# A change to a kernel

A Trainium2 kernel in Tile. Each change is traced through the code before it is run; then its result is given, and at the end why.

## The inputs

From the reference program:

~~~python
D_MODEL = 1024
BATCH = 1
SEQ = 128
DEPTH = 2
DEC_BATCH = 1
DEC_SEQ = 256
PAST_LEN = 128
GRID_W = 64
HEAD_DIM = 64
MIX_W = D_MODEL
SGU_W = MIX_W // 4
SGU_GROUPS = SGU_W // HEAD_DIM
SGU_CHUNK = 128
DIFF_HEADS = (MIX_W // 4) // HEAD_DIM
DIFF_DV = HEAD_DIM
DIFF_DQK = HEAD_DIM // 2
DIFF_SCALE = DIFF_DQK ** -0.5
GQA_HEADS = (MIX_W // 2) // HEAD_DIM
GQA_KV_HEADS = GQA_HEADS // 4
GQA_GROUP = GQA_HEADS // GQA_KV_HEADS
GQA_SCALE = HEAD_DIM ** -0.5
IN_SIZES = (SGU_W, SGU_W, DIFF_HEADS * 2 * DIFF_DQK, DIFF_HEADS * 2 * DIFF_DQK, DIFF_HEADS * DIFF_DV, GQA_HEADS * HEAD_DIM, GQA_KV_HEADS * HEAD_DIM, GQA_KV_HEADS * HEAD_DIM)
IN_W = 2 * SGU_W + 2 * DIFF_HEADS * 2 * DIFF_DQK + DIFF_HEADS * DIFF_DV + (GQA_HEADS + 2 * GQA_KV_HEADS) * HEAD_DIM
QBLOCK = 128
ADA_CHUNKS = 6
N_KEYS = 128
N_EXPERTS = N_KEYS * N_KEYS
PEER_HEADS = 8
PEER_TOPK = 16
PEER_QDIM = 128
PEER_HALF = PEER_QDIM // 2
TOKEN_BLOCK = 128
ROPE_THETA = 10000.0
EPS = 1e-6
~~~

The reference program's inputs, by name, type and shape:

~~~text
x_prompt: float32 [1, 128, 1024]
x_sample: float32 [1, 256, 1024]
cache_diff_k: float32 [1, 2, 128, 4, 2, 32]
cache_diff_v: float32 [1, 2, 128, 4, 64]
cache_gqa_k: float32 [1, 2, 128, 2, 64]
cache_gqa_v: float32 [1, 2, 128, 2, 64]
c: float32 [1, 1024]
c_ctx: float32 [1024]
ada_w: float32 [2, 1024, 6144]
ada_b: float32 [2, 6144]
norm1_g: float32 [2, 1024]
norm2_g: float32 [2, 1024]
w_in: float32 [2, 1024, 2048]
sgu_norm_g: float32 [2, 256]
sgu_w: float32 [2, 4, 128, 128]
sgu_b: float32 [2, 4, 128]
diff_lq1: float32 [2, 32]
diff_lk1: float32 [2, 32]
diff_lq2: float32 [2, 32]
diff_lk2: float32 [2, 32]
diff_subln_g: float32 [2, 64]
gqa_qnorm_g: float32 [2, 64]
gqa_knorm_g: float32 [2, 64]
w_out: float32 [2, 1024, 1024]
peer_wq: float32 [2, 1024, 1024]
peer_subkeys: float32 [2, 2, 128, 64]
peer_u: float32 [2, 16384, 1024]
peer_v: float32 [2, 16384, 1024]
final_g: float32 [1024]
~~~

## The kernel

This version passes the check below. Parts that the changes do not touch are left out, as marked.

~~~python
import math
from contextlib import ExitStack
import concourse.bass as bass
import concourse.tile as tile
from concourse import mybir
from concourse.masks import make_identity
from concourse._compat import with_exitstack
F32 = mybir.dt.float32
BF16 = mybir.dt.bfloat16
F16 = mybir.dt.float16
F32R = mybir.dt.float32r
I32 = mybir.dt.int32
U32 = mybir.dt.uint32
AF = mybir.ActivationFunctionType
ALU = mybir.AluOpType
AX = mybir.AxisListType
D = 1024
KC = D // 128
DEPTH = 2
PAST = 128
NKEYS = 128
PH = 8
TOPK = 16
NSLOT = PH * TOPK
EPS = 1e-6
NEG = -3.0e38
DSCALE = 32 ** -0.5
GSCALE = 64 ** -0.5
GSC = 16384.0
NRAW, NHL, NG, NUG, NVG = 4, 8, 5, 2, 3
EARLY, SLOT_COST, ADA_COST, P_START, S_START, P_RATE = (24, 48), 5.0, 12.0, (-4.0, 4.0), (8.0, 100.0), 1.0
CANDS = ((0, 1, 16, 0), (1, 1, 8, 16), (2, 2, 8, 24), (4, 4, 4, 40), (8, 8, 1, 56))
NROW = 256 + 64 + 64 + 64 + 4 * 32
POFF = 20000
AFREE = 6
SPJ, SPQ = 0, 0
CN, CP, CA, CW, CQ, CT = 6.0, 2.0, 0.8, 9.0, 1.0, (2.0, 0.4, 2.0)
TICK, PTOFF = (0, 0), (1000, 0)
JOINT, JC = (0, 0), (16.0, 1.0, 5.0)
ADA0 = (30.0, 15.0, 300)
NEWT = (1, 0, 0)
EFREE = (0, 24)
AOFF, DOFF = 5000, 0
LEFT, LCOST = 0, 5.0
FIN, PFIN = (110, 110), (126, 126)
RW, RWP = 'tile', 'tile'
NA, AW, C0, AWID, PACE = (16, 16), 3.5, 0, 3, (0.42, 0.44)
SETS = ((), range(0, 16), range(0, 8), range(8, 16), range(0, 16, 2), range(0, 24, 3), range(0, 32, 4), range(0, 128, 8),
        range(0, 128, 5), range(48, 64), range(48, 64, 2), range(16, 18), range(16, 20), range(16, 24), range(16, 32, 2),
        range(48, 64, 4), range(16, 128, 6), range(16, 128, 12))
U4, V4 = (0, 0), (6, 5)
NACT = (1, 1)
PSET = ((), (1, 2, 1, 2, 2), (1, 2, 1, 3, 1), (1, 2, 2, 2, 1), (1, 1, 2, 2, 2))
ALT, TOUCH = (0, 0), (0, 0)
WR, S5, KB_, CPS, WIN, DPOS = (4, 4), (4, 6), (4, 6), 0, 0, 0
CPSETS = ((2, 3, 3), (1, 3, 4), (2, 4, 2), (1, 4, 3), (3, 3, 2))
LOFF, PLOW, PLATE, ADAS = 0, (-1, -1), 0, 0
SOFF, PS = 0, (0, 0)
GRP, DGELU, PAIR, VLATE = 4, 0, False, 0
PEV, DGB, PK = (0, 0), 2, (1, 0)
TCK = dict(schedule_with_timeline_sim=True)
HOOK = []
class Follow:
    def __init__(self, eng):
        self.eng, self.last = eng, None
    def __getattr__(self, name):
        f = getattr(self.eng, name)
        def g(*a, **k):
            self.last = f(*a, **k)
            for h in HOOK:
                h(self.last)
            return self.last
        return g
class Stream:
    def __init__(self, name, nb, row, blk0, past):
        self.name, self.nb, self.row, self.blk0, self.past = name, nb, row, blk0, past
        self.T = nb * 128
        self.NK = nb + (1 if past else 0)
        self.KT = self.NK * 128
        self.next = {}
@with_exitstack
def trunk_kernel(ctx, tc, xin, silu_c, wts, adab, ccol, crow, finalg, rope, ohc, io2, skt,
                 sgut, lkT, lv, ut, ug, vg, y, ck_d, cv_d, ck_g, cv_g):
    nc = tc.nc
    V, A, TE, SY, GP = nc.vector, nc.scalar, nc.tensor, nc.sync, nc.gpsimd
    cp = ctx.enter_context(tc.tile_pool(name="cp", bufs=1))
    pp = ctx.enter_context(tc.tile_pool(name="pp", bufs=1))
    sp = ctx.enter_context(tc.tile_pool(name="sp", bufs=2))
    gpool = ctx.enter_context(tc.tile_pool(name="gpool", bufs=1))
    sm = ctx.enter_context(tc.tile_pool(name="sm", bufs=4))
    dpool = ctx.enter_context(tc.tile_pool(name="dpool", bufs=2, space=bass.MemoryType.DRAM))
    V, TE, A, GP = Follow(V), Follow(TE), Follow(A), Follow(GP)
    cur = {}
    def bank(name, st=None):
        if st is not None and name + st.name in cur["tags"]:
            name += st.name
        tag, n = cur["tags"][name]
        return cur["psum"].tile([128, 512], F32, tag=tag, name=name, bufs=n)
    def psum_phase(es, name, tags):
        cur["psum"] = es.enter_context(tc.tile_pool(name=name, bufs=1, space=bass.MemoryType.PSUM, reuse_waits=RWP))
        cur["tags"] = {n: (t, k) for t, (k, names) in tags.items() for n in names}
    def evac(out, in_, scale=1.0):
        A.activation(out, in_, AF.Copy, scale=scale)
    ident = cp.tile([128, 128], F32, name="ident")
    make_identity(nc, ident)
    mhalf = cp.tile([128, 16], F32, name="mhalf")
    GP.memset(mhalf, -0.5)
    sT = cp.tile([128, KC, 32], F32, name="sT")
    SY.dma_start(sT, silu_c)
    A.activation(sT, sT, AF.Silu)
    rows16 = cp.tile([128, 2, 16, 16], F16, name="rows16")
    A.dma_start(rows16, ohc)
    c15 = cp.tile([128, NSLOT], U32, name="c15")
    GP.memset(c15, 15)
    c1 = cp.tile([128, 8], U32, name="c1")
    GP.memset(c1, 1)
    ropet = cp.tile([128, 2, 96], F32, name="ropet")
    A.dma_start(ropet, rope)
    P = Stream("p", 1, 0, 0, False)
    S = Stream("s", 2, 1, 1, True)
    P.x = [xin[0]]
    S.x = [xin[1], xin[2]]
    def rstd_of(ss, n, width, newton=False):
        r = sm.tile([128, 8], F32, name="rstd")
        r = r[:, 0:width]
        V.tensor_scalar(r, ss, 1.0 / n, EPS, op0=ALU.mult, op1=ALU.add)
        if newton:
            i, t = sm.tile([128, 8], U32, name="rsqi")[:, 0:width], sm.tile([128, 8], F32, name="rsqt")[:, 0:width]
# ... lines 129 to 138 left out
    def transposes(cols, st=None):
        pt = bank("pt", st)
        for i, c in enumerate(cols):
            TE.transpose(pt[:, i * 128:(i + 1) * 128], c, ident)
        return pt
    class Layer:
        pass
    def new_layer(l):
        L = Layer()
        L.l, L.have = l, set()
        L.lam_init = 0.8 - 0.6 * math.exp(-0.3 * l)
        L.modT = sp.tile([128, 4, KC, 2], F32, name="modT")
        L.cc = sp.tile([128, 20], F32, name="cc")
        A.dma_start(L.cc, ccol[l])
        L.grow = dpool.tile([2, 2, 128, 128], F32, name="grow")
        return L
    def ada_chunk(L, j, pieces):
        which, half = divmod(j, 2)
        L.have.add(j)
        ab = sm.tile([128, 128], F32, name="ab", bufs=2)
        A.dma_start(ab, adab[L.l, j])
        ps = bank("pada")
# ... lines 161 to 167 left out
        row = sm.tile([128, 128], F32, name="row", bufs=2)
        V.tensor_tensor(row, ps[:, 0:128], ab, op=ALU.add)
        if which in (2, 5):
# ... lines 171 to 173 left out
        pv = pt[:, 0:128].rearrange("p (q r) -> p q r", r=32)[:, :, 0:2]
# ... lines 175 to 181 left out
    def gate_half(L, which, half, row, gb):
        src = L.grow[which, half].rearrange("(q r) c -> q r c", r=32)[:, row, :]
        A.dma_start(gb.rearrange("p (q c) -> p q c", q=4), src[None].to_broadcast([128, 4, 128]))
    def gate_rows(L, which, row, gb):
        src = L.grow[which].rearrange("h (q r) c -> h q r c", r=32)[:, :, row, :]
        A.dma_start(gb.rearrange("p (h q c) -> p h q c", h=2, q=4), src[None].to_broadcast([128, 2, 4, 128]))
    class Retrieval:
        LAG = GRP
        def __init__(self, l):
            self.l, self.n = l, 0
            self.dots, self.wgt = {}, {}
            self.acc = self.pe = None
            self.gelu = False
        def gather(self, table, s, name, bufs):
            t = gpool.tile([128, D], F32, name=name, bufs=bufs)
            GP.indirect_dma_start(out=t, out_offset=None, in_=table[self.l],
                                  in_offset=bass.IndirectOffsetOnAxis(ap=P.ei[:, s:s + 1], axis=0))
            return t
        def slot_u(self, s):
            t = self.gather(ug, s, "ugt", NUG)
            if s % GRP == 0:
                self.d = sm.tile([128, GRP], F32, name="dots")
            d, q = self.d, s % GRP
            V.scalar_tensor_tensor(t, t, 1.0, P.h2, op0=ALU.mult, op1=ALU.mult, accum_out=d[:, q:q + 1])
            if q == GRP - 1:
                z, gate = sm.tile([128, GRP], F32, name="gz"), P.gate[:, s + 1 - GRP:s + 1]
# ... lines 208 to 218 left out
        def slot_v(self, s):
            t = self.gather(vg, s, "vgt", NVG)
            w = self.wgt[s // GRP][:, s % GRP:s % GRP + 1]
            if self.pe:
                dg = self.pool.tile([128, 128], F32, name="dg", bufs=DGB)
# ... lines 224 to 229 left out
            if self.acc is None:
                self.acc = gpool.tile([128, D], F32, name="pacc")
# ... lines 232 to 234 left out
        def step(self):
            if self.n < NSLOT:
                self.slot_u(self.n)
            if self.LAG <= self.n < NSLOT + self.LAG:
                self.slot_v(self.n - self.LAG)
            self.n += 1
        def upto(self, n):
            while self.n < n:
                self.step()
    def chain(L, early_ada, Ln, R0):
        l = L.l
        with ExitStack() as es:
            tp = es.enter_context(tc.tile_pool(name=f"tp{l}", bufs=1, reuse_waits=RW))
# ... lines 248 to 256 left out
            def s512(st, name, w=512):
                t = tp.tile([128, 512], F32, tag="s512" + st.name, name=name, bufs=S5[0] if st is P else S5[1])
                return t[:, 0:w]
            def keysw(st, name):
                return tp.tile([128, st.KT], F32, tag="keys" + st.name, name=name, bufs=KB_[1] if st.past else KB_[0])
            def load_x(st, b, eng=SY):
                t = tp.tile([128, D], F32, tag="x" + st.name, name="x", bufs=st.nb)
                eng.dma_start(t, st.x[b])
                st.xs[b] = t
            def wpiece(i, p, st, ll=l):
                t = tp.tile([128, 1024], F32, tag="w" + st.name, name="w", bufs=WR[st.past])
                SY.dma_start(t, wts[ll, i, :, p * 1024:(p + 1) * 1024])
                return t
            def kpieces(i, st, ll=l):
                return [wpiece(i, p, st, ll).rearrange("p (k n) -> p k n", n=512) for p in range(4)]
            if TOUCH[l]:
                for tag, w, n in (("xs", 1024, 2), ("ws", 1024, 4), ("cr", NROW, 1), ("sgu", 512, 1), ("sk", 256, 1)):
                    tp.tile([128, w], F32, tag=tag, name=tag, bufs=n)
# ... lines 275 to 281 left out
            cr = tp.tile([128, NROW], F32, name="cr")
            A.dma_start(cr, crow[l].to_broadcast([128, NROW]))
            sgu = tp.tile([128, 4, 128], F32, name="sgu")
            A.dma_start(sgu, sgut[l])
            sk = tp.tile([128, 256], F32, name="sk")
            A.dma_start(sk, skt[l])
            lq = cr[:, 448:576].rearrange("p (a b d) -> p a b d", a=2, b=2)
            pr = sm.tile([128, 2, 32], F32, name="pr", bufs=1)
            V.tensor_tensor(pr, lq[:, :, 0, :], lq[:, :, 1, :], op=ALU.mult)
            sl_ = sm.tile([128, 2], F32, name="sl")
            V.tensor_reduce(sl_, pr, axis=AX.X, op=ALU.add)
            A.activation(sl_, sl_, AF.Exp)
            nlam = tp.tile([128, 1], F32, name="nlam")
            V.tensor_tensor(nlam, sl_[:, 1:2], sl_[:, 0:1], op=ALU.subtract)
            V.tensor_scalar(nlam, nlam, -L.lam_init, None, op0=ALU.add)
            subg = tp.tile([128, 64], F32, name="subg")
            V.tensor_scalar(subg, cr[:, 256:320], 1.0 - L.lam_init, None, op0=ALU.mult)
            def ada(M, js, cost, free=12):
                for j in js:
                    while j >= free and not cur["queried"]:
                        yield 3
                    ada_chunk(M, j, kpieces(j, P, M.l))
                    yield cost
            def need(*js):
                while not L.have.issuperset(js):
                    yield 1.0
            def normed_T(st, n, hT, blocks):
                yield from need(*range(6 * n, 6 * n + 4))
                for b in blocks:
                    xn = st.xs[b]
                    ss = sm.tile([128, 1], F32, name="ss")
# ... lines 313 to 328 left out
            def mm_tok(i, rows, st, name="mm"):
                ws = early_w.pop((i, st.name), None) or kpieces(i, st)
                pss = [bank(name, st) for _ in rows]
                for p in range(4):
                    for ps, (hT, b) in zip(pss, rows):
                        for kk in range(2):
                            k = 2 * p + kk
                            TE.matmul(ps, hT[:, k, b * 128:(b + 1) * 128], ws[p][:, kk, :],
                                      start=(k == 0), stop=(k == KC - 1))
                return pss
# ... lines 339 to 352 left out
            def head_rstd(st, src, n):
                sq = s512(st, "sq", n * 64)
                A.activation(sq, src, AF.Square)
                ss = sm.tile([128, 8], F32, name="ssq")
                V.tensor_reduce(ss[:, 0:n], sq.rearrange("p (h d) -> p h d", d=64), axis=AX.X, op=ALU.add)
                return rstd_of(ss[:, 0:n], 64, n, newton=NEWT[1] and st.past and n == 4)
            def qknorm(st, ps, n, gain, out):
                r = head_rstd(st, ps, n)
                ov = out.rearrange("p (h d) -> p h d", d=64)
                pv = ps.rearrange("p (h d) -> p h d", d=64)
                V.tensor_tensor(ov, pv, r[:, :, None].to_broadcast([128, n, 64]), op=ALU.mult)
                V.tensor_tensor(ov, ov, gain[:, None, :].to_broadcast([128, n, 64]), op=ALU.mult)
            def alloc_mix(st):
                n = st.name
                st.dqT = tp.tile([128, 2, st.T], F32, name=f"dqT{n}")
                st.dkT = tp.tile([128, 2, st.KT], F32, name=f"dkT{n}")
                st.gqT = tp.tile([128, 4, st.T], F32, name=f"gqT{n}")
                st.gkT = tp.tile([128, st.KT], F32, name=f"gkT{n}")
                st.v = tp.tile([128, st.NK, 384], F32, name=f"v{n}")
                st.mixT = tp.tile([128, KC, st.T], F32, name=f"mixT{n}", tag=f"mixT{n}")
                if st.past:
                    A.dma_start(st.dkT[:, :, st.T:], lkT[l, :, 0:2, :])
                    A.dma_start(st.gkT[:, st.T:], lkT[l, :, 2, :])
                    A.dma_start(st.v[:, st.nb, :], lv[l])
            def post0(st, b, ps):
# ... lines 378 to 380 left out
                ss = sm.tile([128, 1], F32, name="ss")
# ... lines 382 to 397 left out
            def post1(st, b, ps):
                dqk = s512(st, "dqk")
                if st.past:
                    rope_to(st, dqk, ps, 16, 16, b)
                else:
                    A.activation(dqk, ps, AF.Copy)
                    SY.dma_start(ck_d[l], dqk[:, 256:512])
                pt = transposes([dqk[:, i * 128:(i + 1) * 128] for i in range(4)], st)
                sl = slice(b * 128, (b + 1) * 128)
                A.activation(st.dqT[:, :, sl], pt[:, 0:256].rearrange("p (a t) -> p a t", a=2), AF.Copy, scale=DSCALE)
                V.tensor_copy(st.dkT[:, :, sl], pt[:, 256:512].rearrange("p (a t) -> p a t", a=2))
# ... lines 409 to 422 left out
            def post3(st, b, ps):
                gq = s512(st, "gq")
                qknorm(st, ps, 8, cr[:, 320:384], gq)
                if st.past:
                    gr = s512(st, "gqr")
                    rope_to(st, gr, gq, 8, 32, b)
                    gq = gr
                pt = transposes([gq[:, i * 128:(i + 1) * 128] for i in range(4)], st)
                evac(st.gqT[:, :, b * 128:(b + 1) * 128], pt.rearrange("p (a t) -> p a t", a=4), scale=GSCALE)
            def softmax_exp(st, ps, e, sums):
                nm = sm.tile([128, 1], F32, name="nm")
                V.tensor_reduce(nm, ps[:, 0:st.KT], axis=AX.X, op=ALU.max, negate=True)
                A.activation(e, ps[:, 0:st.KT], AF.Exp, bias=nm, accum_out=sums)
            def wT_of(st, w):
                pt = transposes([w[:, k * 128:(k + 1) * 128] for k in range(st.NK)], st)
                wT = keysw(st, "wT")
                evac(wT[:, 0:st.KT], pt[:, 0:st.KT])
                return wT
            def diff_head(st, b, h, po):
                sl = slice(b * 128, (b + 1) * 128)
                es_ = []
                sums = sm.tile([128, 2], F32, name="sums")
# ... lines 445 to 469 left out
            def diff_out(st, b, po):
                sl = slice(b * 128, (b + 1) * 128)
                pv = po.rearrange("p (a x y d) -> p a x y d", a=2, x=2, y=2)
                ob = s512(st, "ob", 256)
                obv = ob.rearrange("p (h d) -> p h d", h=4)
                for h in range(4):
                    A.activation(obv[:, h, :], pv[:, h // 2, h % 2, h % 2, :], AF.Copy)
                r = head_rstd(st, ob, 4)
                for h in range(4):
                    V.scalar_tensor_tensor(obv[:, h, :], obv[:, h, :], r[:, h:h + 1], subg, op0=ALU.mult, op1=ALU.mult)
                pt = transposes([ob[:, 0:128], ob[:, 128:256]], st)
                evac(st.mixT[:, 2:4, sl], pt[:, 0:256].rearrange("p (a t) -> p a t", a=2))
            def gqa_head(st, b, h, po):
# ... lines 483 to 488 left out
                sums = sm.tile([128, 2], F32, name="sums")
# ... lines 490 to 505 left out
            def attention(st, blocks):
                po = [bank("po", st) for _ in blocks]
                yield from merge([diff_head(st, b, h, po[b]) for h in range(4) for b in blocks], AWID)
                for b in blocks:
                    diff_out(st, b, po[b])
                pg = [bank("pg", st) for _ in blocks]
                yield from merge([gqa_head(st, b, h, pg[b]) for h in range(8) for b in blocks], AWID)
                for b in blocks:
                    evac(st.mixT[:, 4:8, b * 128:(b + 1) * 128], pg[b].rearrange("p (a t) -> p a t", a=4))
            def merge(gens, width):
                gens, live = list(gens), []
                while gens or live:
                    while gens and len(live) < width:
                        live.append(gens.pop(0))
                    for g in list(live):
                        cost = next(g, None)
                        if cost is None:
                            live.remove(g)
                        else:
                            yield cost
            tasks = []
            def spawn(g, at):
                tasks.append([at, len(tasks), g])
            def run_tasks():
                live = tasks
                while live:
                    t = min(live, key=lambda t: (t[0], t[1]))
                    cur["now"] = t[0]
                    cost = next(t[2], None)
                    if cost is None:
                        live.remove(t)
                    else:
                        t[0] += cost
            def wout(st, blocks):
# ... lines 540 to 552 left out
                for b in blocks:
                    xd = dpool.tile([128, D], F32, name=f"x1{st.name}{b}")
                    SY.dma_start(xd, st.xs[b])
                    st.x[b] = xd
            def peer_q(st, h2T, qT):
                if st.past and SPQ:
                    wk = split_ring()
# ... lines 560 to 575 left out
            def top16(src, sv, si, tmp):
                V.max(sv[:, 0:8], src)
                V.max_index(si[:, 0:8], sv[:, 0:8], src)
                V.match_replace(tmp, sv[:, 0:8], src, NEG)
                V.max(sv[:, 8:16], tmp)
                V.max_index(si[:, 8:16], sv[:, 8:16], tmp)
            def peer_topk(st, b, qT, gscale):
                alt = "01"[st.past if ALT[l] else st.past and b == 0]
                sv = tp.tile([128, PH, 2, 16], F32, name="sv", tag="sv" + alt)
                si = tp.tile([128, PH, 2, 16], U32, name="si", tag="si" + alt)
                ts_ = tp.tile([128, PH, 16], F32, name="ts", tag="ts" + alt)
                ti = tp.tile([128, PH, 16], U32, name="ti", tag="ti" + alt)
# ... lines 588 to 603 left out
                gate = tp.tile([128, PH, 16], F32, name="gate", tag="gate" + alt) if st.past else pp.tile([128, PH, 16], F32, name="gateP")
                V.tensor_tensor(gate, ts_, ts_[:, :, 0:1].to_broadcast([128, PH, 16]), op=ALU.subtract)
                A.activation(gate, gate, AF.Exp)
                gs = sm.tile([128, PH], F32, name="gs")
# ... lines 608 to 627 left out
                eo = tp.tile([128, 2, NSLOT], F32, name="eo", tag="eo" + alt)
# ... lines 629 to 644 left out
            R = Retrieval(l)
# ... lines 646 to 661 left out
            def split_ring():
                return pp.tile([128, 4, 1024], F32R, name="wk", tag="G4")
            def split_w(wk, n, w):
                wh, wl = wk[:, 2 * (n % 2)], wk[:, 2 * (n % 2) + 1]
                A.activation(wh, w, AF.Copy)
                V.tensor_tensor(wl, w, wh.bitcast(F32), op=ALU.subtract)
                return wh, wl
            def split_h(st):
                if st is P:
                    hi = pp.tile([128, KC, st.T], F32R, name="hhp", tag="h2")
                    lo = tp.tile([128, KC, st.T], F32R, name="hlp", tag="xp", bufs=1)
                else:
                    hi = pp.tile([128, KC, st.T], F32R, name="hh", tag="hh")
                    lo = pp.tile([128, KC, st.T], F32R, name="hl", tag="hl")
# ... lines 676 to 681 left out
                return out
            def mm_split(i, where, hl, wk, name):
                ws = early_w.pop((i, "s"), None) or kpieces(i, S)
                pss = [bank(name) for _ in where]
# ... lines 686 to 710 left out
            def head(st):
                if not st.past and R0 is not None and LEFT:
# ... lines 713 to 720 left out
                    xd = dpool.tile([128, D], F32, name="x2p")
# ... lines 722 to 731 left out
                hT = hp.tile([128, KC, st.T], F32, name=f"hT{st.name}")
                st.hT = hT
                yield from normed_T(st, 0, hT, range(st.nb))
            def rest(st):
                hp = pp if st.past else tp
                st.h2T = hp.tile([128, KC, st.T], F32, name=f"hT{st.name}")
                if st.past:
                    st.hh = pp.tile([128, KC, st.T], F32R, name="hh", tag="hh")
                    st.hl = pp.tile([128, KC, st.T], F32R, name="hl", tag="hl")
                    st.i12 = pp.tile([128, 2, st.T], F16, name="i12")
                    st.gg = pp.tile([128, 2, st.T], F16, name="gg")
# ... lines 743 to 751 left out
                qT = tp.tile([128, PH, st.T], F32, name="qT", tag="mixT" + st.name)
                yield from peer_q(st, st.h2T, qT)
                if st.past:
                    cur["queried"] = True
                    if TICK[l]:
                        tick = sm.tile([128, 1], F32, name="tick", bufs=1)
# ... lines 758 to 762 left out
                if not st.past:
                    st.h2 = pp.tile([128, D], F32, name="h2", tag="h2")
# ... lines 765 to 770 left out
                    ef = tp.tile([128, NSLOT], F32, name="ef")
                    V.scalar_tensor_tensor(ef, eo[:, 0], float(NKEYS), eo[:, 1], op0=ALU.mult, op1=ALU.add)
                    st.ei = pp.tile([128, NSLOT], I32, name="ei")
# ... lines 774 to 785 left out
            def ahead():
                for c in range(0, NA[l], 2):
                    ps = bank("mm", S)
                    for j in range(2):
                        t = tp.tile([128, 1024], F32, tag="ws", name="w", bufs=WR[1])
# ... lines 791 to 794 left out
                    if c == 0:
                        S.act = pp.tile([128, 16, S.T], F32, name="act", tag="G4")
                    A.activation(S.act[:, c:c + 2, :], ps.rearrange("p (j t) -> p j t", j=2), AF.Gelu_apprx_tanh)
                    yield AW * 2
            def lower(g, offset):
                while True:
                    with tc.high_priority(offset=-offset):
                        cost = next(g, None)
                    if cost is None:
                        return
                    yield cost
            def result(g, box):
                box.append((yield from g))
            def slower(g, rate):
                for cost in g:
                    yield cost / rate
            def early():
# ... lines 812 to 819 left out
                if R.pe is not None:
                    with tc.high_priority(offset=-POFF):
                        new = R.acc is None
                        if new:
                            R.acc = gpool.tile([128, D], F32, name="pacc")
# ... lines 825 to 839 left out
            def left():
                R0.gelu = False
                while R0.n < NSLOT + R0.LAG:
                    R0.step()
                    yield LCOST
            if R0 is not None and LEFT:
                spawn(lower(left(), LOFF), 0.0)
            if JOINT[l]:
                spawn(joint(), P_START[l])
            else:
                spawn(lower(stream(P), PLOW[l]) if PLOW[l] >= 0 else stream(P), P_START[l])
                spawn(lower(stream(S), SOFF) if SOFF >= 0 else stream(S), S_START[l])
            run_tasks()
            return R
    def experts(L, R):
        l = L.l
        last = l == DEPTH - 1
        with ExitStack() as es:
            bp = es.enter_context(tc.tile_pool(name=f"bp{l}", bufs=1, reuse_waits=RW))
            psum_phase(es, f"pb{l}", {"pG": (2, ("pG", "pada", "pt")), "pP": (2, ("pP",)), "acc": (4, ("acc",))})
            ohio = bp.tile([128, 128, 16], F16, name="ohio")
            SY.dma_start(ohio, io2)
            def raw(src):
                t = bp.tile([128, 1024], F32, tag="raw", name="raw", bufs=NRAW)
                SY.dma_start(t, src)
                return t
            def split(src):
                hi = bp.tile([128, 1024], F32R, tag="hl", name="hi", bufs=NHL)
                A.activation(hi, src, AF.Copy)
                lo = bp.tile([128, 1024], F32R, tag="hl", name="lo", bufs=NHL)
                V.tensor_tensor(lo, src, hi.bitcast(F32), op=ALU.subtract)
                return hi, lo
            G = {}
            def g_tile(i):
                tag = f"G{i % 5}"
                return (pp if tag == "G4" else bp).tile([128, 16, S.T], F32, tag=tag, name="G")
            def g_chunk(half, t0):
                if t0 == 0:
                    for e in range(4):
                        G[half * 4 + e] = g_tile(half * 4 + e)
                ts_ = slice(t0, t0 + 16)
                o2 = bp.tile([128, 128, 16], F16, tag="hl", name="o2", bufs=NHL)
                V.tensor_tensor(o2, ohio, S.i12[:, 1, None, ts_].to_broadcast([128, 128, 16]), op=ALU.is_equal)
                o1 = bp.tile([128, 64, 16], F16, tag="hl" if PAIR else "o1", name="o1", bufs=NHL if PAIR else 2)
                V.tensor_tensor(o1, ohio[:, half * 64:half * 64 + 64, :],
                                S.i12[:, 0, None, ts_].to_broadcast([128, 64, 16]), op=ALU.is_equal)
                rr = bp.tile([128, 2, 64, 16], F16, tag="hl", name="rr", bufs=NHL)
                V.tensor_tensor(rr, o1[:, None].to_broadcast([128, 2, 64, 16]),
                                S.gg[:, :, None, ts_].to_broadcast([128, 2, 64, 16]), op=ALU.mult)
                for g in range(2):
                    ps = bank("pG")
                    pv = ps.rearrange("p (t i) -> p t i", t=8)
                    for t in range(8):
                        for x in range(2):
                            TE.matmul(pv[:, t, :], o2[:, :, g * 8 + t], rr[:, x, :, g * 8 + t], start=(x == 0), stop=(x == 1))
                    for e in range(4):
                        A.activation(G[half * 4 + e][:, :, t0 + g * 8:t0 + g * 8 + 8],
                                     pv[:, :, e * 16:(e + 1) * 16].rearrange("p t i -> p i t"), AF.Copy, scale=1.0 / GSC)
            acc = [bank("acc") for _ in range(4)]
            R.gelu = DGELU
            def upass(c, u):
                if c < NA[l]:
                    act = S.act[:, c, :]
                else:
                    ps = bank("pP")
                    ops = [(x, h) for x, h in zip(u, (S.h2T,))] if len(u) == 1 else [(u[0], S.hh), (u[1], S.hh), (u[0], S.hl)]
                    n = 0
                    for k in range(KC):
                        for a, b in ops:
                            TE.matmul(ps[:, 0:S.T], a[:, k * 128:(k + 1) * 128], b[:, k, :],
                                      start=(n == 0), stop=(n == len(ops) * KC - 1))
                            n += 1
                    act = bp.tile([128, S.T], F32, name="act", bufs=2)
                    A.activation(act, ps[:, 0:S.T], AF.Gelu_apprx_tanh)
                W = bp.tile([128, S.T], F32, name="W", bufs=2)
                V.tensor_tensor(W, act, G[c // 16][:, c % 16, :], op=ALU.mult)
                if c in SETS[V4[l]]:
                    return (W,)
                wh = bp.tile([128, S.T], F32R, name="wh", bufs=2)
                A.activation(wh, W, AF.Copy)
                wl = bp.tile([128, S.T], F32R, name="wl", bufs=2)
                V.tensor_tensor(wl, W, wh.bitcast(F32), op=ALU.subtract)
                return wh, wl
            def vpass(c, w, v):
                ops = [(w[0], v[0])] if len(v) == 1 else [(w[0], v[0]), (w[0], v[1]), (w[1], v[0])]
                for tb in range(2):
                    for n, (a, b) in enumerate(ops):
                        for half in range(2):
                            TE.matmul(acc[tb * 2 + half], a[:, tb * 128:(tb + 1) * 128], b[:, half * 512:(half + 1) * 512],
                                      start=(c == 0 and n == 0), stop=(c == NKEYS - 1 and n == len(ops) - 1))
            for t0 in range(0, S.T, 16):
                g_chunk(0, t0)
            halves = (slice(0, 512), slice(512, 1024))
            def updated(x2, x, g, acc2):
                for hs, xh, gh, ah in zip(halves, x, g, acc2):
                    V.tensor_tensor(x2[:, hs], ah, gh, op=ALU.mult)
                    V.tensor_tensor(x2[:, hs], x2[:, hs], xh, op=ALU.add)
            def normed_out(st, b, x, out):
                ss = sm.tile([128, 1], F32, name="ss")
                A.activation(out, x, AF.Square, accum_out=ss)
                r = rstd_of(ss, D, 1)
                V.scalar_tensor_tensor(out, x, r, fin["fg"], op0=ALU.mult, op1=ALU.mult)
                SY.dma_start(y[st.blk0 + b], out)
            fin = {}
            def finish(c):
                late_p = not last and LEFT
                if c == FIN[l]:
                    sp, sq = (g_tile(i).rearrange("p a t -> p (a t)").rearrange("p (n d) -> p n d", d=D) for i in (8, 9))
                    for i, n in enumerate(("xs0", "xs1", "gs")):
                        fin[n] = [sq[:, i, hs] for hs in halves]
                    fin["xp0"] = [sp[:, 0, hs] for hs in halves]
                    fin["gp"] = [sp[:, 1, hs] for hs in halves]
                    fin["fg"], fin["out"] = sp[:, 2], [sp[:, 3], sp[:, 0]]
                    for st in (P, S):
                        if st is P and late_p:
                            continue
                        for b in range(st.nb):
                            for hs, t in zip(halves, fin[f"x{st.name}{b}"]):
                                A.dma_start(t, st.x[b][:, hs])
                        for half, t in enumerate(fin["g" + st.name]):
                            gate_half(L, 1, half, st.row, t)
                    if last:
                        A.dma_start(fin["fg"], finalg.to_broadcast([128, D]))
                if c == PFIN[l] and not late_p:
                    st, accs = P, [[R.acc[:, hs] for hs in halves]]
                elif c == NKEYS:
                    st, accs = S, [acc[0:2], acc[2:4]]
                else:
                    return
                if st is S:
                    t = pp.tile([128, 2, D], F32, name="x2s", tag="hh")
                    x2 = [t[:, 0], t[:, 1]]
                else:
                    x2 = [R.acc if last else pp.tile([128, D], F32, name="x2p", tag="h2")]
                for b in range(st.nb):
                    updated(x2[b], fin[f"x{st.name}{b}"], fin["g" + st.name], accs[b])
                    if last:
                        normed_out(st, b, x2[b], fin["out"][b])
                        continue
                    xd = dpool.tile([128, D], F32, name=f"x2{st.name}{b}")
                    GP.dma_start(xd, x2[b])
                    st.x[b], st.next[b] = xd, x2[b]
            def dense_loop():
                prev = []
                def load_v(c):
                    v = raw(vg[l][c * 128:(c + 1) * 128, :])
                    return (v,) if c in SETS[V4[l]] else split(v)
                def slots(c):
                    if c < C0 or 48 <= c < 64 and not WIN:
                        return
                    if WIN:
                        part = (c + 1 - C0) / (PFIN[l] - C0)
                    else:
                        part = (PACE[l] * (c + 1 - C0) / (48 - C0) if c < 48 else
                                PACE[l] + (1 - PACE[l]) * (c - 63) / (PFIN[l] - 64))
                    goal = NSLOT + R.LAG - (0 if last else LEFT)
                    with tc.issue_after(V.last.ins):
                        R.upto(min(goal, EARLY[l] + math.ceil((goal - EARLY[l]) * part)))
                for c in range(NKEYS + 1):
                    if c < NKEYS:
                        u = None
                        if DPOS == 1:
                            slots(c)
                        if c >= NA[l]:
                            u = raw(ut[l, c])
                            u = (u,) if c in SETS[U4[l]] else split(u)
                        if DPOS == 2:
                            slots(c)
                        v = None if VLATE else load_v(c)
                        w = upass(c, u)
                        if prev:
                            pc, pw, pv = prev.pop()
                            vpass(pc, pw, pv or load_v(pc))
                        prev.append((c, w, v))
                        if 48 <= c < 64:
                            g_chunk(1, (c - 48) * 16)
                        if DPOS == 0:
                            slots(c)
                    if c == NKEYS:
                        pc, pw, pv = prev.pop()
                        vpass(pc, pw, pv or load_v(pc))
                    finish(c)
            dense_loop()
    L, R = new_layer(0), None
    for l in range(DEPTH):
        Ln = new_layer(l + 1) if l + 1 < DEPTH else None
        R = chain(L, l == 0, Ln, R)
        R.L = L
        experts(L, R)
        L = Ln
def _layout(inputs):
    import numpy as np
    f = {k: np.asarray(v) for k, v in inputs.items()}
    f32 = np.float32
    a = {}
    a["xin"] = np.concatenate([f["x_prompt"].reshape(1, 128, D), f["x_sample"].reshape(2, 128, D)], 0)
    cs = np.stack([f["c_ctx"], f["c"][0]], -1)
    a["silu_c"] = np.concatenate([cs, np.zeros((D, 30), f32)], -1).reshape(KC, 128, 32).transpose(1, 0, 2)
    def chunks(w):
        n = w.shape[-1] // 512
        return w.reshape(DEPTH, KC, 128, n, 512).transpose(0, 3, 2, 1, 4).reshape(DEPTH, n, 128, KC * 512)
    w_in = f["w_in"]
    gq = w_in[:, :, 1280:1792].reshape(DEPTH, D, 8, 64)[:, :, [0, 4, 1, 5, 2, 6, 3, 7], :].reshape(DEPTH, D, 512)
    w_in = np.concatenate([w_in[:, :, 0:1280], w_in[:, :, 1920:2048], w_in[:, :, 1792:1920], gq], -1)
    wq = f["peer_wq"].reshape(DEPTH, KC, 128, 2, 4, 128).transpose(0, 3, 2, 4, 1, 5).reshape(DEPTH, 2, 128, KC * 512)
    a["wts"] = np.concatenate([chunks(f["ada_w"]), chunks(w_in), chunks(f["w_out"]), wq], 1)
    adab = np.zeros((DEPTH, 12, 4, 32, 128), f32)
    adab[:, :, :, 0:2, :] = f["ada_b"].reshape(DEPTH, 12, 4, 1, 128)
    a["adab"] = adab.reshape(DEPTH, 12, 128, 128)
    col = lambda w: w.reshape(DEPTH, -1, 128).transpose(0, 2, 1)
    a["ccol"] = np.concatenate([col(f["norm1_g"]), col(f["norm2_g"]), f["sgu_b"].transpose(0, 2, 1)], -1)
    a["crow"] = np.concatenate([f[k] for k in ("sgu_norm_g", "diff_subln_g", "gqa_qnorm_g", "gqa_knorm_g",
                                               "diff_lq1", "diff_lk1", "diff_lq2", "diff_lk2")],
                               -1).reshape(DEPTH, 1, NROW)
    a["finalg"] = f["final_g"].reshape(1, D)
    tabs = []
    for dim in (32, 64):
        row = np.repeat(np.arange(4, dtype=f32), 64)
        colp = np.tile(np.arange(64, dtype=f32), 4)
        q = dim // 4
        inv = (f32(10000.0) ** (-np.arange(q, dtype=f32) / f32(q))).astype(f32)
        ang = np.concatenate([row[:, None] * inv, colp[:, None] * inv], -1).astype(f32)
        tabs += [np.cos(ang).astype(f32), np.sin(ang).astype(f32)]
    a["rope"] = np.concatenate(tabs, -1).reshape(2, 128, 96).transpose(1, 0, 2)
    start = np.array([off + i * nb for _, na, nb, off in CANDS for i in range(na)])
    a["ohc"] = np.broadcast_to(np.stack([start, np.arange(16)])[None, :, :, None], (128, 2, 16, 16)).astype(np.float16)
    a["io2"] = np.broadcast_to(np.arange(128, dtype=np.float16)[None, :, None], (128, 128, 16))
    skt = np.zeros((DEPTH, 128, 256), f32)
    sk = f["peer_subkeys"]
    skt[:, 0:64, 0:128] = sk[:, 0].transpose(0, 2, 1)
# ... lines 1070 to 1073 left out
    gk = f["cache_gqa_k"][0].reshape(DEPTH, 128, 1, 128).transpose(0, 3, 2, 1)
    a["lkT"] = np.concatenate([dk, gk], 2)
    a["lv"] = np.concatenate([f["cache_diff_v"][0].reshape(DEPTH, 128, 256),
                              f["cache_gqa_v"][0].reshape(DEPTH, 128, 128)], -1)
    u = f["peer_u"]
    a["ut"] = u.reshape(DEPTH, NKEYS, 128, KC, 128).transpose(0, 1, 4, 3, 2).reshape(DEPTH, NKEYS, 128, D)
    for l in range(DEPTH):
        a[f"ug{l}"] = u[l]
        a[f"vg{l}"] = f["peer_v"][l]
    return {k: np.ascontiguousarray(v) for k, v in a.items()}
_OUTS = [("y", (3, 128, D)), ("ck_d", (DEPTH, 128, 256)), ("cv_d", (DEPTH, 128, 256)),
         ("ck_g", (DEPTH, 128, 128)), ("cv_g", (DEPTH, 128, 128))]
def kernel(**inputs):
# ... lines 1087 to 1090 left out
    for name, arr in _layout(inputs).items():
        arrays[f"in_{name}"] = arr
        t = nc.dram_tensor(f"in_{name}", arr.shape, mybir.dt.from_np(arr.dtype), kind="ExternalInput").ap()
# ... lines 1094 to 1096 left out
    for name, shape in _OUTS:
        args[name] = nc.dram_tensor(f"out_{name}", shape, F32, kind="ExternalOutput").ap()
# ... lines 1099 to 1106 left out
~~~

## The check

Each version is built for the chip and then run in the instruction-level simulator with its race detector on. The run must end, and the outputs must be finite and agree with the reference within bounds. A version can fail by a data race, a semaphore race, a deadlock, NaN or inf, wrong values, a read of memory that it has not written, or a refusal by the build. The simulator fills memory that was never written with NaN and refuses most reads of bytes that still belong to an earlier tile. Tile gives a tile its slot at its first write; tiles of one tag take their slots in the order in which the code first writes them, while other ready work may be reordered; a deadlock over slots is found when the kernel is built.

## Change 1, to the kernel above

~~~diff
--- before.py
+++ after.py
@@ -28,7 +28,7 @@
 GSCALE = 64 ** -0.5
 GSC = 16384.0
 NRAW, NHL, NG, NUG, NVG = 4, 8, 5, 2, 3
-EARLY, SLOT_COST, ADA_COST, P_START, S_START, P_RATE = (24, 48), 5.0, 12.0, (-4.0, 4.0), (8.0, 100.0), 1.0
+EARLY, SLOT_COST, ADA_COST, P_START, S_START, P_RATE = (24, 20), 5.0, 12.0, (-4.0, 4.0), (8.0, 8.0), 1.0
 CANDS = ((0, 1, 16, 0), (1, 1, 8, 16), (2, 2, 8, 24), (4, 4, 4, 40), (8, 8, 1, 56))
 NROW = 256 + 64 + 64 + 64 + 4 * 32
 POFF = 20000
@@ -48,7 +48,7 @@
 SETS = ((), range(0, 16), range(0, 8), range(8, 16), range(0, 16, 2), range(0, 24, 3), range(0, 32, 4), range(0, 128, 8),
         range(0, 128, 5), range(48, 64), range(48, 64, 2), range(16, 18), range(16, 20), range(16, 24), range(16, 32, 2),
         range(48, 64, 4), range(16, 128, 6), range(16, 128, 12))
-U4, V4 = (0, 0), (6, 5)
+V4 = (0, 1, 8, 9, 16, 17, 24, 25), (0, 1, 6, 7, 12, 13, 18, 19)
 NACT = (1, 1)
 PSET = ((), (1, 2, 1, 2, 2), (1, 2, 1, 3, 1), (1, 2, 2, 2, 1), (1, 1, 2, 2, 2))
 ALT, TOUCH = (0, 0), (0, 0)
@@ -56,7 +56,7 @@
 CPSETS = ((2, 3, 3), (1, 3, 4), (2, 4, 2), (1, 4, 3), (3, 3, 2))
 LOFF, PLOW, PLATE, ADAS = 0, (-1, -1), 0, 0
 SOFF, PS = 0, (0, 0)
-GRP, DGELU, PAIR, VLATE = 4, 0, False, 0
+GRP, DGELU = 4, 1
 PEV, DGB, PK = (0, 0), 2, (1, 0)
 TCK = dict(schedule_with_timeline_sim=True)
 HOOK = []
@@ -857,8 +857,13 @@
         with ExitStack() as es:
             bp = es.enter_context(tc.tile_pool(name=f"bp{l}", bufs=1, reuse_waits=RW))
             psum_phase(es, f"pb{l}", {"pG": (2, ("pG", "pada", "pt")), "pP": (2, ("pP",)), "acc": (4, ("acc",))})
-            ohio = bp.tile([128, 128, 16], F16, name="ohio")
+            ohio = bp.tile([128, 128], F16, name="ohio")
             SY.dma_start(ohio, io2)
+            i12 = bp.tile([128, 2, S.T, 2], F16, name="i12d")
+            V.tensor_copy(i12, S.i12[:, :, :, None].to_broadcast([128, 2, S.T, 2]))
+            gg = bp.tile([128, S.T, 2, 2], F16, name="ggd")
+            for x in range(2):
+                V.tensor_copy(gg[:, :, x], S.gg[:, x, :, None].to_broadcast([128, S.T, 2]))
             def raw(src):
                 t = bp.tile([128, 1024], F32, tag="raw", name="raw", bufs=NRAW)
                 SY.dma_start(t, src)
@@ -878,54 +883,58 @@
                     for e in range(4):
                         G[half * 4 + e] = g_tile(half * 4 + e)
                 ts_ = slice(t0, t0 + 16)
-                o2 = bp.tile([128, 128, 16], F16, tag="hl", name="o2", bufs=NHL)
-                V.tensor_tensor(o2, ohio, S.i12[:, 1, None, ts_].to_broadcast([128, 128, 16]), op=ALU.is_equal)
-                o1 = bp.tile([128, 64, 16], F16, tag="hl" if PAIR else "o1", name="o1", bufs=NHL if PAIR else 2)
-                V.tensor_tensor(o1, ohio[:, half * 64:half * 64 + 64, :],
-                                S.i12[:, 0, None, ts_].to_broadcast([128, 64, 16]), op=ALU.is_equal)
-                rr = bp.tile([128, 2, 64, 16], F16, tag="hl", name="rr", bufs=NHL)
-                V.tensor_tensor(rr, o1[:, None].to_broadcast([128, 2, 64, 16]),
-                                S.gg[:, :, None, ts_].to_broadcast([128, 2, 64, 16]), op=ALU.mult)
+                keys = ohio.rearrange("p (k d) -> p k d", d=2)
+                o2 = bp.tile([128, 16, 128], F16, tag="hl", name="o2", bufs=NHL)
+                V.tensor_tensor(o2.rearrange("p t (k d) -> p t k d", d=2), keys[:, None].to_broadcast([128, 16, 64, 2]),
+                                i12[:, 1, ts_, None, :].to_broadcast([128, 16, 64, 2]), op=ALU.is_equal)
+                o1 = bp.tile([128, 16, 64], F16, name="o1")
+                V.tensor_tensor(o1.rearrange("p t (k d) -> p t k d", d=2),
+                                keys[:, None, half * 32:half * 32 + 32].to_broadcast([128, 16, 32, 2]),
+                                i12[:, 0, ts_, None, :].to_broadcast([128, 16, 32, 2]), op=ALU.is_equal)
+                rr = bp.tile([128, 16, 2, 64], F16, tag="hl", name="rr", bufs=NHL)
+                V.tensor_tensor(rr.rearrange("p t x (k d) -> p t x k d", d=2),
+                                o1.rearrange("p t (k d) -> p t k d", d=2)[:, :, None].to_broadcast([128, 16, 2, 32, 2]),
+                                gg[:, ts_, :, None, :].to_broadcast([128, 16, 2, 32, 2]), op=ALU.mult)
                 for g in range(2):
                     ps = bank("pG")
                     pv = ps.rearrange("p (t i) -> p t i", t=8)
                     for t in range(8):
                         for x in range(2):
-                            TE.matmul(pv[:, t, :], o2[:, :, g * 8 + t], rr[:, x, :, g * 8 + t], start=(x == 0), stop=(x == 1))
+                            TE.matmul(pv[:, t, :], o2[:, g * 8 + t, :], rr[:, g * 8 + t, x, :], start=(x == 0), stop=(x == 1))
                     for e in range(4):
                         A.activation(G[half * 4 + e][:, :, t0 + g * 8:t0 + g * 8 + 8],
                                      pv[:, :, e * 16:(e + 1) * 16].rearrange("p t i -> p i t"), AF.Copy, scale=1.0 / GSC)
             acc = [bank("acc") for _ in range(4)]
             R.gelu = DGELU
-            def upass(c, u):
+            def upass(c, us):
+                G2 = G[c // 16][:, c % 16:c % 16 + 2, :]
                 if c < NA[l]:
-                    act = S.act[:, c, :]
+                    W = S.act[:, c:c + 2, :]
                 else:
-                    ps = bank("pP")
-                    ops = [(x, h) for x, h in zip(u, (S.h2T,))] if len(u) == 1 else [(u[0], S.hh), (u[1], S.hh), (u[0], S.hl)]
-                    n = 0
-                    for k in range(KC):
-                        for a, b in ops:
-                            TE.matmul(ps[:, 0:S.T], a[:, k * 128:(k + 1) * 128], b[:, k, :],
-                                      start=(n == 0), stop=(n == len(ops) * KC - 1))
-                            n += 1
-                    act = bp.tile([128, S.T], F32, name="act", bufs=2)
-                    A.activation(act, ps[:, 0:S.T], AF.Gelu_apprx_tanh)
-                W = bp.tile([128, S.T], F32, name="W", bufs=2)
-                V.tensor_tensor(W, act, G[c // 16][:, c % 16, :], op=ALU.mult)
-                if c in SETS[V4[l]]:
+                    ps = bank("pP").rearrange("p (j t) -> p j t", j=2)
+                    for j, u in enumerate(us):
+                        ops = [(u[0], S.hh), (u[1], S.hh), (u[0], S.hl)]
+                        for k in range(KC):
+                            for n, (a, b) in enumerate(ops):
+                                TE.matmul(ps[:, j, :], a[:, k * 128:(k + 1) * 128], b[:, k, :],
+                                          start=(k == 0 and n == 0), stop=(k == KC - 1 and n == 2))
+                    W = bp.tile([128, 2, S.T], F32, name="W")
+                    A.activation(W, ps, AF.Gelu_apprx_tanh)
+                V.tensor_tensor(W, W, G2, op=ALU.mult)
+                if c in V4[l]:
                     return (W,)
-                wh = bp.tile([128, S.T], F32R, name="wh", bufs=2)
+                wh = bp.tile([128, 2, S.T], F32R, name="wh", bufs=2)
                 A.activation(wh, W, AF.Copy)
-                wl = bp.tile([128, S.T], F32R, name="wl", bufs=2)
+                wl = bp.tile([128, 2, S.T], F32R, name="wl", bufs=2)
                 V.tensor_tensor(wl, W, wh.bitcast(F32), op=ALU.subtract)
                 return wh, wl
             def vpass(c, w, v):
+                j = c % 2
                 ops = [(w[0], v[0])] if len(v) == 1 else [(w[0], v[0]), (w[0], v[1]), (w[1], v[0])]
                 for tb in range(2):
                     for n, (a, b) in enumerate(ops):
                         for half in range(2):
-                            TE.matmul(acc[tb * 2 + half], a[:, tb * 128:(tb + 1) * 128], b[:, half * 512:(half + 1) * 512],
+                            TE.matmul(acc[tb * 2 + half], a[:, j, tb * 128:(tb + 1) * 128], b[:, half * 512:(half + 1) * 512],
                                       start=(c == 0 and n == 0), stop=(c == NKEYS - 1 and n == len(ops) - 1))
             for t0 in range(0, S.T, 16):
                 g_chunk(0, t0)
@@ -981,9 +990,16 @@
                     st.x[b], st.next[b] = xd, x2[b]
             def dense_loop():
                 prev = []
+                def load_u(c):
+                    return split(raw(ut[l, c])) if c >= NA[l] else None
                 def load_v(c):
                     v = raw(vg[l][c * 128:(c + 1) * 128, :])
-                    return (v,) if c in SETS[V4[l]] else split(v)
+                    return (v,) if c - c % 2 in V4[l] else split(v)
+                def vpair():
+                    pc, pw = prev.pop()
+                    for c in (pc, pc + 1):
+                        vpass(c, pw, load_v(c))
+                        yield c
                 def slots(c):
                     if c < C0 or 48 <= c < 64 and not WIN:
                         return
@@ -995,30 +1011,19 @@
                     goal = NSLOT + R.LAG - (0 if last else LEFT)
                     with tc.issue_after(V.last.ins):
                         R.upto(min(goal, EARLY[l] + math.ceil((goal - EARLY[l]) * part)))
-                for c in range(NKEYS + 1):
-                    if c < NKEYS:
-                        u = None
-                        if DPOS == 1:
-                            slots(c)
-                        if c >= NA[l]:
-                            u = raw(ut[l, c])
-                            u = (u,) if c in SETS[U4[l]] else split(u)
-                        if DPOS == 2:
-                            slots(c)
-                        v = None if VLATE else load_v(c)
-                        w = upass(c, u)
-                        if prev:
-                            pc, pw, pv = prev.pop()
-                            vpass(pc, pw, pv or load_v(pc))
-                        prev.append((c, w, v))
+                for c in range(0, NKEYS, 2):
+                    w = upass(c, [load_u(c), load_u(c + 1)])
+                    late = vpair() if prev else iter(())
+                    for j in range(2):
+                        next(late, None)
                         if 48 <= c < 64:
-                            g_chunk(1, (c - 48) * 16)
-                        if DPOS == 0:
-                            slots(c)
-                    if c == NKEYS:
-                        pc, pw, pv = prev.pop()
-                        vpass(pc, pw, pv or load_v(pc))
-                    finish(c)
+                            g_chunk(1, (c + j - 48) * 16)
+                        slots(c + j)
+                        finish(c + j)
+                    prev.append((c, w))
+                for _ in vpair():
+                    pass
+                finish(NKEYS)
             dense_loop()
     L, R = new_layer(0), None
     for l in range(DEPTH):
@@ -1063,7 +1068,7 @@
     a["rope"] = np.concatenate(tabs, -1).reshape(2, 128, 96).transpose(1, 0, 2)
     start = np.array([off + i * nb for _, na, nb, off in CANDS for i in range(na)])
     a["ohc"] = np.broadcast_to(np.stack([start, np.arange(16)])[None, :, :, None], (128, 2, 16, 16)).astype(np.float16)
-    a["io2"] = np.broadcast_to(np.arange(128, dtype=np.float16)[None, :, None], (128, 128, 16))
+    a["io2"] = np.broadcast_to(np.arange(128, dtype=np.float16)[None, :], (128, 128))
     skt = np.zeros((DEPTH, 128, 256), f32)
     sk = f["peer_subkeys"]
     skt[:, 0:64, 0:128] = sk[:, 0].transpose(0, 2, 1)
~~~

### Trace

1. The diff in order.
 - EARLY becomes (24, 20) and S_START (8.0, 8.0). These change emission order in `chain` and the slot pace.
 - U4 is removed, and V4 becomes two tuples of even chunk numbers.
 - PAIR and VLATE are removed, and DGELU goes 0 to 1.
 - `ohio` shrinks from [128,128,16] to [128,128] F16. `i12d` [128,2,256,2] and `ggd` [128,256,2,2] F16 are new in `bp`.
 - `g_chunk` has o2 [128,16,128] and rr [128,16,2,64] under tag "hl". o1 [128,16,64] has its own tag with bufs 1, and the matmul slices change.
 - `upass` works on a pair: one pP bank holds two groups, and W is [128,2,256] with bufs 1. wh and wl are [128,2,256] with bufs 2, and "act" is gone.
 - `vpass` takes j = c % 2.
 - `dense_loop` is a pair loop whose `load_v` happens at vpass.
 - `io2` is [128,128] on the host.

2. Removed names. U4, PAIR and VLATE were read in `upass`, `g_chunk` and `dense_loop`, and the printed readers are gone. V4 was read as `SETS[V4[l]]` in two printed places, both replaced. SETS stays defined. DPOS stays defined and is unread in the printed lines. An unseen reader of U4 in an omitted line cannot be judged.

3. Space in bp, per partition.
 - Removed: ohio 4096 B; o1 at bufs 2, 2 x 2048 = 4096; act 2 x 1024; W 2 x 1024; wh 2 x 1024; wl 2 x 1024. The sum is 4096+4096+8192 = 16384.
 - Added: ohio 256; i12d 2·256·2·2 = 2048; ggd 2048; o1 2048; W 2048; wh 4096; wl 4096. The sum is 16640.
 - Growth is 256 B. The total with the pools cp, pp and gpool is not formed here. Such small growth is not evidence of overflow.

4. Shapes of the copies. `S.i12` is [128,2,256]. `S.i12[:, :, :, None]` broadcast to [128,2,256,2] matches i12d. `gg[:, :, x]` is [128,256,2], and `S.gg[:, x, :, None]` broadcasts to [128,256,2]. Both are SBUF F16 VectorE copies at partition 0. S.i12 and S.gg are written in the chain, whose writers are partly unseen. The previous `g_chunk` read the same bytes, and here the reads are earlier in the experts phase but after `run_tasks()`, so they are traced after the writers.

5. DMA `SY.dma_start(ohio, io2)`: `io2` comes from `_layout` as (128,128) float16 and the tensor takes `arr.shape`. Both sides are [128,128] F16. Does the value mean the same? Row value = column index, formerly value i at [p,i,t], so yes. An assert on shapes in the omitted part of `kernel` is unseen.

6. `g_chunk`, t0 = 0.
 - `keys` is [128,64,2]. `keys[:, None]` goes to [128,16,64,2], and `i12[:, 1, ts_, None, :]` is [128,16,1,2] broadcast to [128,16,64,2]. The output view is [128,16,64,2], with index k*2+d equal to the key number, so o2[p,t,i] = (i == i12[p,1,t]). This is the transpose of the old o2[p,i,t].
 - Four dims with partition fit the 4-D pattern.
 - o1 uses keys half*32 to half*32+32, which are keys half*64 to half*64+63, as before.
 - rr output is [128,16,2,32,2], five dims with partition. Can it be encoded? The Trainium skill describes an operand as a 4-D tensor layout of step/num pairs, with partitions separate. That leaves four free dims: 16, 2, 32, 2.
 - On the output, t, x, k and d are contiguous: strides 128, 64, 2, 1. Source o1 has strides 64, 0, 2, 1. gg has strides 4 (t), 2 (x), 0 (k), 1 (d). Four free dims each.

7. Is four free dims too many for a two-source op? The Trainium skill names `s3s3d3_tt` as three 3-D patterns. If tensor_tensor uses this layout, each operand needs at most three free dims after merging. Output: 16,2,32,2 merges wholly to a run of 2048. o1: d and k merge (strides 1, 2 with count 2) into 64 elements, giving [64,16],[0,2],[1,64], three dims. gg: t and x strides 4 and 2 with x count 2 merge into [2,32]; then [0,32],[1,2], three dims. So each merges on its own to three or fewer.
 - The old rr op had operands o1 [0,2],[16,64],[1,16] and gg [256,2],[0,64],[1,16], three free dims. The old o2 op had ohio contiguous.
 - Whether the builder merges each operand separately is not stated in anything printed. The 3-D limit is quoted only for that named layout, and that tensor_tensor uses it is suggested by the name. Each operand has a three-dim form, so no printed line forces a refusal.

8. Matmul operands: `o2[:, g*8+t, :]` is [128,128] contiguous and `rr[:, g*8+t, x, :]` is [128,64]. The old forms were [128,128] step 16 and [128,64] step 16. Output pv[:, t, :] is [128,64]. The product sums over p of o2[p,i]·rr[p,i'], as before. F16 to F32 PSUM is unchanged. start at x == 0 and stop at x == 1 run back to back per t, so no two groups interleave in the bank.

9. o1 with bufs 1. The o1 reader is only the rr op on VectorE, so the next o1 write follows that read in queue order and Tile tracks it. No cycle arises.

10. `upass` PSUM.
 - `bank("pP").rearrange("p (j t) -> p j t", j=2)` is [128,2,256]. j = 0: 8 x 3 = 24 matmuls, start at k=0,n=0. j = 1 then starts and clears bits over the whole 2 KiB bank × quadrants.
 - Does this lose j = 0? Group 0 has finished all 24 matmuls, TensorE matmuls run in program order, and only bits are cleared, not data. Reordering by the scheduler is the question: both groups write the same bank tile. If group 1's first matmul were hoisted between group 0's, group 0 would overwrite its sums. The Trainium skill says the second `first_mm` clears the first group's bits. Tile serialises by tracked dependencies on one tile; disjoint columns may have no dependency recorded.
 - `ahead` uses the same pattern: `ps.rearrange("p (j t) -> p j t", j=2)` with two j's in one bank, and `transposes` packs four starts into a bank. Same-engine instructions otherwise go by priority, which is trace order, with group 1's operands (`load_u(c+1)`) split after group 0's. Hoisting would require u(c+1) ready before u(c), and hi/lo share one tag written in code order.
 - Within group 0 each matmul needs only u[0], u[1], S.hh and S.hl. S.hh and S.hl are ready. Group 1's first matmul needs hi(c+1), which ACT writes after hi(c); group 0's lo(c) on VectorE could be later than hi(c+1). Its second matmul reads lo(c). So at the instant group 0 sits waiting on lo(c), hi(c+1) may be ready, and a priority heap could in principle pick group 1's start if bank-level dependency did not order them. The bank tracker is described as serialising same-bank pairs of two engines within a tensor, while two TensorE instructions get queue order only. Whether the scheduler keeps trace order for matmuls in one bank tile is not shown, and the unprinted lines of `ahead` may run the identical interleaving.

11. `W = S.act[:, c:c+2, :]` when c < 16, then `V.tensor_tensor(W, W, G2)` in place.
 - S.act is a pp tile with tag "G4" [128,16,256]. It was read only in `upass`; now it is overwritten in place. Each c pair is written once, so no later reader expects the old value. In-place elementwise with identical patterns is safe.
 - G2 = G[c//16][:, c%16:c%16+2, :] is [128,2,256]. c = 14 gives 14:16, within 16.
 - g_tile(4) has tag "G4" and is first written by g_chunk(1, 0) at c = 48. Readers of S.act: the multiply, wh, wl, and for V4 chunks (0, 8 at l=0; 0, 6, 12 at l=1) the vpass itself as W. The last, vpass of pair 14, is traced at c = 16, before 48. Release is reachable.

12. Tags "hl", NHL = 8, in order. Trip c = 16: load_u(16) hi, lo; load_u(17) hi, lo; then vpass of pair 14 loads v14 (hi, lo) and v15 (hi, lo). All four u tiles are live until upass matmuls, which precede. With 8 slots, u takes 4 and v(c-2), v(c-1) take 4.
 - Trip c = 48: u48, u49; vpass 46, g_chunk (o2, rr), vpass 47, g_chunk. Each use is consumed right after its load, so older tiles always free without waiting on later ones. No cycle.
 - Raw, 4 slots: u c and c+1, v one or two; each is read by split or directly by vpass when in V4. Raw for a V4 chunk is released after vpass.

13. W bufs 1 in the slot. At c = 16 and 24 for l=0 (in V4), `return (W,)` keeps W live until vpass of that pair, in the next trip. Next trip's `upass` at c = 18 writes W with the activation before `vpair` for pair 16 is traced: order is `w = upass(c, ...)` first, then `late = vpair()`. The activation for pair 18 needs the only W slot, held by pair 16's W until vpass(16) and vpass(17) have read it.
 - Is that a cycle? vpass(16) waits on v16 raw and W16, and on PE order. upass(18)'s matmuls come before vpass(16) in trace, and write pP, not W; they do not need W18. The activation for W18 waits for vpass(17).
 - vpass(16) needs raw(v16), whose tag slots hold u18, u19, free after split. v16 is single, not split, so it needs no ACT instruction. With ACT in order, activation W18 is blocked, and anything traced after it on ACT too if the queue follows trace. v17 needs raw only: `c - c % 2` = 16 is in V4, so also unsplit. So vpass 16 and 17 need DMA and PE only. The DMAs are issued by SY. Raw slots: u18, u19 raws are read by ACT splits traced before the W18 activation, then v16, v17 take two slots.
 - l=1: pair 18 is in V4, the same shape. Pairs below NA use S.act, so no W slot is involved. The scheduler, allocating a slot at first write, can order vpass(17) before activation W18, since nothing in vpass depends on W18. The VectorE multiply W18 waits behind; vpass needs nothing from it.

14. Pair 22 into 24 with split: W is released after wh and wl, so the next activation waits only for VectorE. wh, wl bufs 2: pair c's wh is written while c-2's is live until vpass, two slots suffice. At c = 26, wh(26) comes after W24's release, since it reads W26, whose activation waits for the only W slot.

15. `slots` inside the pair: `tc.issue_after(V.last.ins)` needs V.last to exist; the multiply precedes. `slots(c + j)` covers c = 0..127, with c < 48 and 64..127. EARLY[1] = 20: part runs from 0 to 1 and goal 132, so upto(20 + ceil(112·part)) reaches 132 at part ≥ 1. Layer 1: C0 = 0; c = 125 gives (125-63)/62 = 1. PFIN = 126, `finish(126)` comes after slots(126). R.acc is complete.
 - FIN = 110 is hit by j = 0 at c = 110. G tiles 8 and 9 reuse tags G3 and G4; i % 5 gives 3 and 4. G3 (chunks 48-63) and G4 (64-79) were last read at upass c = 78, before 110.
 - g_chunk(1) writes G[4..7] at c = 48..63, tags G4, G0, G1, G2. G0..G2 are for chunks 0-47, last read at c = 46. upass(64) needs G[4], complete after g_chunk at 63.

16. `vpass` flags: start at c == 0, n == 0, and stop at c == 127 with n last. c = 127: 126 not in V4, ops length 3. j = c % 2 selects the half of W, while `pw` covers the pair. v0 unsplit is F32 with W F32: at c=0 w = (W,), v = (v,), matching. Vpass of 0 and 1 is traced at c = 2. All 128 chunks are covered, with the final pair after the loop.

17. DGELU = 1: `R.gelu = DGELU` selects a branch of `slot_u`, lines omitted. In `early` the gelu field starts False. The branch presumably trades activation form; its numerics cannot be read here. S_START and EARLY alter only the emission order in `chain`: P at 4.0 and S at 8.0 for l=1, much like l=0's -4.0 and 8.0. Could psum or tile tags cross-wait? Layer 0 runs S_START 8.0 in the same `chain`, though with `early_ada` set; NA is the same.

18. Forecast. No printed line gives a certain fault. The riskiest accesses are the W single slot held through V4 pairs, closed by the vpass operands needing only DMA and PE, and the two accumulation groups in one pP bank, which `ahead` already shapes alike. The rr pattern merges to at most three free dims per operand. Residual doubt is on DGELU and the layer 1 start. The likely outcome is a pass.

Verdict before the run: it passes the check (chance of passing: 70 in 100).

### Result

The version passed the check. It also gave the right result on a Trainium2 chip.

## Why change 1 passed

A near version was refused by the build:

~~~text
AssertionError: Matmult output 0 (pG_4127): the access pattern [[512, 128], [0, 2], [1, 64]] ([step, count] pairs, steps in elements) names some elements more than once. No semaphore wait can go between two writes of one instruction, and bass does not define which of them stays (an accumulating DMA loses additions). Name each element once, or split the instruction into several, each waiting for the one before to complete.
  line 1037, in trunk_kernel: experts(L, R)
  line 940, in experts: g_chunk(0, t0)
  line 902, in g_chunk: TE.matmul(pv[:, t, None, :].to_broadcast([128, 2, 64]), o2[:, g * 8 + t, :], rr[:, g * 8 + t],
  line 69, in g: self.last = f(*a, **k)
~~~

From that version to this one (the hunks that bear on the fault; 7 others are left out):

~~~diff
--- before.py
+++ after.py
@@ -900,6 +900,6 @@
                     pv = ps.rearrange("p (t i) -> p t i", t=8)
                     for t in range(8):
-                        TE.matmul(pv[:, t, None, :].to_broadcast([128, 2, 64]), o2[:, g * 8 + t, :], rr[:, g * 8 + t],
-                                  start=True, stop=True)
+                        for x in range(2):
+                            TE.matmul(pv[:, t, :], o2[:, g * 8 + t, :], rr[:, g * 8 + t, x, :], start=(x == 0), stop=(x == 1))
                     for e in range(4):
                         A.activation(G[half * 4 + e][:, :, t0 + g * 8:t0 + g * 8 + 8],
~~~

The near version fell on the `pG` matmul. Its output was `pv[:, t, None, :].to_broadcast([128, 2, 64])`, and the message prints `[[512, 128], [0, 2], [1, 64]]`: a step of 0 with count 2 names each element twice, so the build refused it. The rule comes from the message; the Trainium skill prints a like rule only for a DMA destination.

Here `for x in range(2)` issues two matmuls onto `pv[:, t, :]`, with `start=(x == 0), stop=(x == 1)`. Each names its 64 columns once. By the skill's PSUM page the first clears the bits and overwrites, and the second adds the other half of `gg`. Eight groups share the bank, but each finishes before the next start, and clearing bits leaves finished data in place. The `pP` bank's two j groups follow the same order.

The other tight place is `W`, with one slot, at V4 pairs such as 16. `w = upass(c, ...)` for 18 is traced before pair 16's `vpass`, so its Gelu waits for `vpass(17)`. `c - c % 2 in V4[l]` leaves v16 and v17 unsplit, so those matmuls need only DMA and TensorE, and the wait ends.

The trace in hindsight. The forecast was right. Step 8 decided it on the matmul the near version broke, and step 13 on the single `W` slot.

Step 11 is false in "the last, vpass of pair 14": 14 is in neither V4 tuple, so that vpass reads wh and wl. The last vpass reading `S.act` is pair 8 at l=0, traced at c = 10, and pair 12 at l=1, traced at c = 14.

Step 17 is false in "S_START and EARLY alter only the emission order in `chain`": `slots` in `dense_loop` reads `EARLY[l]`.

Step 1 is false in "two tuples of even chunk numbers": each V4 tuple also lists odd numbers, such as 1 and 9 at l=0. Both tests, `c in V4[l]` in `upass` and `c - c % 2 in V4[l]` in `load_v`, only try even numbers, so nothing follows from it. Step 2 is false in naming `upass` as a reader of U4, PAIR or VLATE: `g_chunk` read PAIR, `dense_loop` read U4 and VLATE, and `upass` read only V4.

Step 17 guessed at the left-out gelu branch, and step 10 leaned on left-out lines of `ahead`. The pass, on the chip too, settles the five-dim rr operands, the interleaving doubt in this build, DGELU and the layer 1 start.

To carry over. When one broadcast matmul output replaces or is replaced by an accumulation loop, check that each output pattern names every PSUM element once and that each group in a shared bank × quadrant finishes before the next start there. When a reused buffer drops to one slot, check that its last readers need nothing that is queued behind its next writer.
